# A change to a kernel

A Trainium2 kernel in raw Bass. Each change is traced through the code before it is run; then its result is given, and at the end why.

## The inputs

From the reference program:

~~~python
D_MODEL = 1024
BATCH = 1
SEQ = 1024
DEPTH = 1
DEC_BATCH = 8
DEC_SEQ = 8
PAST_LEN = 8192
PAGE_SIZE = 128
N_Q_HEADS = 8
N_KV_HEADS = 2
HEAD_DIM = 64
GQA_GROUP = N_Q_HEADS // N_KV_HEADS
ATT_WIDTH = N_Q_HEADS * HEAD_DIM
KV_WIDTH = N_KV_HEADS * HEAD_DIM
WINDOW = 128
ROPE_THETA = 500000.0
ROT_DIM = HEAD_DIM // 4
POOL_WINDOWS = (2, 4, 8, 16)
POOL_GROUPS = 4
POOL_WIDTH = D_MODEL - ATT_WIDTH
POOL_GROUP_DIM = POOL_WIDTH // POOL_GROUPS
POOL_STATE = 15
MIX_WIDTH = ATT_WIDTH + POOL_WIDTH
IN_WIDTH = ATT_WIDTH + 2 * KV_WIDTH + POOL_WIDTH
N_EXPERTS = 64
TOP_K = 8
N_EXPERT_GROUPS = 8
TOPK_GROUPS = 4
D_EXPERT = 256
D_SHARED = 256
ROUTED_SCALE = 2.5
EXPERT_BLOCK = 128
PLE_DIM = 256
EPS = 1e-6
kernel_name = 'hymba_swa_sink_pool_moe_ple_step'
_drawn_inputs = setup_inputs
def setup_inputs(seed: int = 0) -> dict:
    key = jax.random.key(seed)
    ks = jax.random.split(key, 32)
    def nrm(k, shape, scale):
        return jax.random.normal(k, shape, jnp.float32) * scale
    win = min(WINDOW, PAST_LEN)
    L = DEPTH
    return {
        'x_prompt': nrm(ks[0], (BATCH, SEQ, D_MODEL), 1.0),
        'x_sample': nrm(ks[1], (DEC_BATCH, DEC_SEQ, D_MODEL), 1.0),
        'cache_k': nrm(ks[2], (L, DEC_BATCH, win, N_KV_HEADS, HEAD_DIM), 1.0),
        'cache_v': nrm(ks[3], (L, DEC_BATCH, win, N_KV_HEADS, HEAD_DIM), 1.0),
        'state_pool': nrm(ks[4], (L, DEC_BATCH, POOL_STATE, POOL_WIDTH), 1.0),
        'p_prompt': nrm(ks[5], (L, BATCH, SEQ, PLE_DIM), 1.0),
        'p_sample': nrm(ks[6], (L, DEC_BATCH, DEC_SEQ, PLE_DIM), 1.0),
        'g_mix': 1.0 + nrm(ks[7], (L, D_MODEL), 0.02),
        'w_in': nrm(ks[8], (L, D_MODEL, IN_WIDTH), D_MODEL ** -0.5),
        'attn_sinks': nrm(ks[9], (L, N_Q_HEADS), 1.0),
        'w_pool': nrm(ks[10], (L, POOL_GROUPS, POOL_GROUP_DIM, POOL_GROUP_DIM), POOL_GROUP_DIM ** -0.5),
        'pool_scale': 1.0 + nrm(ks[11], (L, POOL_WIDTH), 0.1),
        'g_att_out': 1.0 + nrm(ks[12], (L, ATT_WIDTH), 0.02),
        'g_pool_out': 1.0 + nrm(ks[13], (L, POOL_WIDTH), 0.02),
        'w_out': nrm(ks[14], (L, MIX_WIDTH, D_MODEL), MIX_WIDTH ** -0.5),
        'g_ffn': 1.0 + nrm(ks[15], (L, D_MODEL), 0.02),
        'w_router': nrm(ks[16], (L, D_MODEL, N_EXPERTS), D_MODEL ** -0.5),
        'router_bias': nrm(ks[17], (L, N_EXPERTS), 0.01),
        'w_exp_gate': nrm(ks[18], (L, N_EXPERTS, D_MODEL, D_EXPERT), D_MODEL ** -0.5),
        'w_exp_up': nrm(ks[19], (L, N_EXPERTS, D_MODEL, D_EXPERT), D_MODEL ** -0.5),
        'w_exp_down': nrm(ks[20], (L, N_EXPERTS, D_EXPERT, D_MODEL), D_EXPERT ** -0.5),
        'w_sh_gate': nrm(ks[21], (L, D_MODEL, D_SHARED), D_MODEL ** -0.5),
        'w_sh_up': nrm(ks[22], (L, D_MODEL, D_SHARED), D_MODEL ** -0.5),
        'w_sh_down': nrm(ks[23], (L, D_SHARED, D_MODEL), D_SHARED ** -0.5),
        'g_ple': 1.0 + nrm(ks[24], (L, D_MODEL), 0.02),
        'w_ple_gate': nrm(ks[25], (L, D_MODEL, D_MODEL), D_MODEL ** -0.5),
        'w_ple_proj': nrm(ks[26], (L, PLE_DIM, D_MODEL), PLE_DIM ** -0.5),
        'g_final': 1.0 + nrm(ks[27], (D_MODEL,), 0.02),
    }
def setup_inputs(seed=0):
    import zlib
    import numpy as np
    out = dict(_drawn_inputs(seed))
    spreads = {}
    factors = {'g_ple': 154.406, 'g_final': 30.096}
    for name, (base, spread) in spreads.items():
        noise = np.random.default_rng([zlib.crc32(name.encode()), seed]).standard_normal(out[name].shape)
        drawn = base * np.exp(spread * noise) if base else spread * noise
        out[name] = jnp.asarray(drawn.astype(out[name].dtype))
    for name, factor in factors.items():
        out[name] = (out[name] * factor).astype(out[name].dtype)
    return out
~~~

## The kernel

This version passes the check below. Parts that the changes do not touch are left out, as marked.

~~~python
from contextlib import ExitStack
import numpy as np
import concourse.bass as bass
from concourse import mybir
F32 = mybir.dt.float32
F32R = mybir.dt.float32r
BF16 = mybir.dt.bfloat16
I32 = mybir.dt.int32
U32 = mybir.dt.uint32
ALU = mybir.AluOpType
ACT = mybir.ActivationFunctionType
AX = mybir.AxisListType
P = 128
D = 1024
SEQ = 1024
PROMPT_TILES = SEQ // P
SEQS = 8
STEPS = 8
NS = SEQS * STEPS
TILES = PROMPT_TILES + 1
SAMPLE = PROMPT_TILES
PAST = 8192
HEADS, KV_HEADS, HD = 8, 2, 64
GROUP = HEADS // KV_HEADS
ATT = HEADS * HD
KV = KV_HEADS * HD
POOL = D - ATT
IN_W = ATT + 2 * KV + POOL
K0, V0, U0 = ATT, ATT + KV, ATT + 2 * KV
WINDOW = 128
HALF = HD // 8
THETA = 500000.0
POOL_WINDOWS = (2, 4, 8, 16)
PG = len(POOL_WINDOWS)
PREFIX = 15
KC = D // P
E = 64
EG = 8
TOP = 8
TOP_GROUPS = 4
FE = 256
FC = FE // P
ROUTED_SCALE = 2.5
PLE = 256
# ... lines 45 to 51 stand in the diff
SPARE_ROW = OVER_ROW + (SEQ + NS) * TOP
Y_ROWS = SPARE_ROW + CAP
def after(eng, sem, value):
    if not (isinstance(value, int) and value <= 0):
        eng.wait_ge(sem, value)
def pool_after(pool, passed, sem, value):
    after(pool, sem, value)
    pool.sem_inc(passed, 1)
class Chain:
    def __init__(self, eng, sem):
        self.eng, self.sem, self.n = eng, sem, 0
    def did(self, ins):
        ins.then_inc(self.sem, 1)
        self.n += 1
    def wait(self):
        self.eng.wait_ge(self.sem, self.n)
    def clear(self):
        self.wait()
        self.eng.sem_clear(self.sem)
        self.n = 0
def rstd(own, pool, dst, src, width, half, ready):
    own.did(pool.tensor_scalar(dst, src, 1.0 / width, EPS, ALU.mult, ALU.add))
    own.wait()
    pool.tensor_tensor(dst, dst, half, ALU.pow).then_inc(ready, 1)
def build(nc, a, o, c):
    rows_dram = nc.dram_tensor("rows_dram", (TILES * P, D), F32, kind="Internal").ap()
    y_dram = nc.dram_tensor("y_dram", (Y_ROWS, D), F32, kind="Internal").ap()
    o_dram = nc.dram_tensor("o_dram", (4, P, HD), F32, kind="Internal").ap()
    with ExitStack() as ctx:
        def sb(name, shape, dt=F32):
            return ctx.enter_context(nc.sbuf_tensor(name, shape, dt))
        keep = dict(
            resid=sb("resid", [P, TILES, D]),
            ident=sb("ident", [P, P]),
            raw_g=sb("raw_g", [P, KC, FE]), raw_u=sb("raw_u", [P, KC, FE]), raw_d=sb("raw_d", [P, FC, D]),
            place=sb("place", [P, E + 2, TILES]),
            w8=sb("w8", [P, TILES, TOP]),
            slots=sb("slots", [P, TILES * TOP], I32),
# ... lines 90 to 94 left out
        router(nc, a, c, keep, rows_dram, y_dram)
        experts(nc, a, c, keep, rows_dram, y_dram)
        output(nc, a, o, keep, y_dram)
def mixer(nc, a, o, c, keep, o_dram):
    resid, ident = keep["resid"], keep["ident"]
    with ExitStack() as ctx:
        def sb(name, shape, dt=F32):
            return ctx.enter_context(nc.sbuf_tensor(name, shape, dt))
# ... lines 103 to 114 left out
        rope = sb("rope", [P, TILES, 2, HALF])
# ... lines 116 to 148 left out
        X = [ctx.enter_context(nc.psum_tensor(f"X{i}", [P, 512], F32)) for i in range(2)]
        Z = [ctx.enter_context(nc.psum_tensor(f"Z{i}", [P, 512], F32)) for i in range(2)]
        S = [ctx.enter_context(nc.psum_tensor(f"S{i}", [P, 512], F32)) for i in range(4)]
# ... lines 152 to 166 left out
        def _(sp):
            sp.dma_start(resid[:, 0, :], a["x_prompt"][0, 0:P, :]).then_inc(x0_ld, 16)
            sp.dma_start(g_mix[:], a["g_mix"][0:1, :].broadcast_to([P, D])).then_inc(c_ld, 16)
# ... lines 170 to 174 left out
            sp.dma_start(p_scale[:], a["pool_scale"][0:1, :].broadcast_to([P, POOL])).then_inc(c_ld, 16)
            sp.dma_start(sink[:], a["attn_sinks"][0:1, :].broadcast_to([P, HEADS])).then_inc(c_ld, 16)
            sp.dma_start(g_mid[:, 0:ATT], a["g_att_out"][0:1, :].broadcast_to([P, ATT])).then_inc(c_ld, 16)
            sp.dma_start(g_mid[:, ATT:D], a["g_pool_out"][0:1, :].broadcast_to([P, POOL])).then_inc(c_ld, 16)
# ... lines 179 to 187 left out
            for src, dst in ((a["cache_k"], o["k_sample"]), (a["cache_v"], o["v_sample"])):
                sp.dma_start(dst[0, :, 0:WINDOW - STEPS], src[0, :, STEPS:WINDOW]).then_inc(copied, 16)
# ... lines 190 to 202 left out
            sp.wait_ge(roped, TILES)
            sp.wait_ge(zk_ev, 2 * TILES)
# ... lines 205 to 213 left out
            sp.wait_ge(o_done, TILES)
            by_seq = o_dram.rearrange("(h g) (i j s) d -> h i g s j d", g=KV_HEADS, i=4, s=STEPS)
            for b in range(SEQS):
                for g in range(KV_HEADS):
                    dst = mix[b * STEPS:(b + 1) * STEPS, g * GROUP * HD:(g + 1) * GROUP * HD]
                    sp.dma_start(dst.rearrange("s (j d) -> s j d", d=HD), by_seq[b // 4, b % 4, g]).then_inc(o_back, 16)
# ... lines 220 to 223 left out
        def _(pool):
# ... lines 225 to 236 left out
            def norms(t, n):
# ... lines 238 to 241 left out
                own.clear()
# ... lines 243 to 383 left out
        def _(act):
            def square_sum(t, n, src):
                act.activation(junk[0:n, :], src, ACT.Square, accum_out=st[0:n, 0:1]).then_inc(sumsq, 1)
# ... lines 387 to 460 left out
        def _(dve):
            own = Chain(dve, dve_own)
            def norm_in(t, n, src):
                dve.wait_ge(rstd_ready, 2 * t + 1)
                dve.scalar_tensor_tensor(out=row[0:n, :].rearrange("p (k q) -> p q k", k=KC),
                                         in0=src.rearrange("p (q k) -> p q k", k=KC), scalar=st[0:n, 1:2],
# ... lines 467 to 472 left out
            def rotate(t, n):
# ... lines 474 to 481 left out
                cs = [rope[0:n, t, i:i + 1, :].broadcast_to([n, heads, HALF]) for i in range(2)]
# ... lines 483 to 487 left out
            def q_copy(t, n):
                dve.wait_ge(qk_tr, t + 1)
                dst, src = qT[:].rearrange("p j q -> p (j q)")[:, 0:GROUP * n], X[0][:, 0:GROUP * n]
                if n != P:
                    dst = dst.rearrange("p (b j s) -> p j b s", j=GROUP, s=STEPS)
                    src = src.rearrange("p (j b s) -> p j b s", j=GROUP, s=STEPS)
                dve.tensor_copy(dst, src).then_inc(qk_ev, 1)
# ... lines 495 to 521 left out
            def add_residual(t, n, dst):
                for half in range(2):
                    dve.wait_ge(proj_done, 2 * t + half + 1)
                    w = slice(half * 512, (half + 1) * 512)
                    dve.tensor_tensor(dst[:, w], Z[half][0:n, :], dst[:, w], ALU.add).then_inc(added, 1)
            def prompt_tile(t, mask):
# ... lines 528 to 531 left out
                for b in range(4):
                    dve.wait_ge(s_done, 4 * t + b + 1)
                    own.did(dve.scalar_tensor_tensor(
                        out=prob[:, 2 * b:2 * b + 2, :], in0=S[b][:].rearrange("p (h k) -> p h k", h=2), scalar=SCALE,
                        in1=amask[:, mask:mask + 1, :].broadcast_to([P, 2, 2 * P]), op0=ALU.mult, op1=ALU.add))
# ... lines 537 to 547 left out
                dve.tensor_tensor(mix[:, 0:ATT].rearrange("p (h d) -> p h d", d=HD),
                                  Z[0][:].rearrange("p (h d) -> p h d", d=HD),
                                  rden[:, :].rearrange("p (h q) -> p h q", q=1).broadcast_to([P, HEADS, HD]),
# ... lines 551 to 554 left out
                own.clear()
            def sample_tile(t):
# ... lines 557 to 568 left out
                own.did(dve.tensor_tensor(picked[:], pick[:], sink[:, :].rearrange("p (a h) -> p a h", a=1).broadcast_to(
# ... lines 570 to 579 left out
                own.wait()
                dve.tensor_scalar(m8[:, 1, 0:4], m8[:, 0, 0:4], -1.0, None, ALU.mult).then_inc(m_ready, 1)
                pool_scale(t, n)
                dve.wait_ge(pts_ev, 9)
                denominators(4)
                dve.wait_ge(o_done, t + 1)
                dve.tensor_tensor(o_s[:], Z[0][:, 0:4 * HD].rearrange("p (c d) -> p c d", c=4),
                                  rden[:, 0:4].rearrange("p (c q) -> p c q", q=1).broadcast_to([P, 4, HD]),
                                  ALU.mult).then_inc(os_ready, 1)
                dve.wait_ge(o_back, 16 * KV_HEADS * SEQS)
                mix_norm(t, n)
                col_copy(t, n, m_tr, m_ev)
                add_residual(t, n, resid[0:n, t, :])
            dve.wait_ge(x0_ld, 16)
            dve.wait_ge(c_ld, 16 * NCONST)
            prompt_tile(0, 0)
            with dve.Fori(1, PROMPT_TILES) as t:
                prompt_tile(t, 1)
            dve.wait_ge(zeroed, 4)
            sample_tile(SAMPLE)
def router(nc, a, c, keep, rows_dram, y_dram):
    resid, ident, place, w8, slots, rounds, y_row = (
        keep[n] for n in ("resid", "ident", "place", "w8", "slots", "rounds", "y_row"))
    LAST = TILES - 1
    with ExitStack() as ctx:
        def sb(name, shape, dt=F32):
            return ctx.enter_context(nc.sbuf_tensor(name, shape, dt))
        def sem(name):
            return ctx.enter_context(nc.semaphore(name))
        w_r = sb("w_r", [P, KC, E])
        s_gate = sb("s_gate", [P, KC, FE])
        s_up = sb("s_up", [P, KC, FE])
# ... lines 612 to 617 stand in the diff
        valid = sb("valid", [P, TILES])
        row = sb("row2", [P, D])
        colT = sb("colT2", [P, KC, P])
        junk = sb("junk2", [P, D], BF16)
        st = sb("st2", [P, 4])
        half = sb("half2", [P, 1])
        zero = sb("zero", [P, D])
        sg = sb("sg", [P, 3, 2 * P])
        hid = sb("hid", [P, FC, P])
        score = sb("score", [P, E])
        biased = sb("biased", [P, E])
        top2 = sb("top2", [P, EG, 8])
        grp = sb("grp", [P, EG])
        gv = sb("gv", [P, 8])
        gi = sb("gi", [P, 8], U32)
        gif = sb("gif", [P, 8])
        geq = sb("geq", [P, EG, TOP_GROUPS])
        pen = sb("pen", [P, EG])
        v8 = sb("v8", [P, 8])
        i8 = sb("i8", [P, 8], U32)
        idx8 = sb("idx8", [P, TILES, TOP])
        pos8 = sb("pos8", [P, TILES, TOP])
        hot = sb("hot", [P, TOP, E])
        prod = sb("prod", [P, TOP, E])
        maskf = sb("maskf", [P, E])
        maskb = sb("maskb", [P, E], BF16)
        sofar = sb("sofar", [P, E], BF16)
        pe_pos = sb("pe_pos", [P, E])
        sel8 = sb("sel8", [P, TOP])
        sums = sb("sums", [P, 2])
        tmp = sb("tmp", [P, 2, TILES * TOP])
        top = sb("top", [1, 2])
        cnt = sb("cnt", [1, 6, E])
        one_f = sb("one_f", [1, P])
        shift = sb("shift", [P, E])
        X = [ctx.enter_context(nc.psum_tensor(f"RX{i}", [P, 512], F32)) for i in range(2)]
        R, G, U, C = (ctx.enter_context(nc.psum_tensor(n, [P, 512], F32)) for n in ("RR", "RG", "RU", "RC"))
        Y = [ctx.enter_context(nc.psum_tensor(f"RY{i}", [P, 512], F32)) for i in range(2)]
        w_ld, sumsq, row_ready, row_st, x_tr, x_ev, r_done, g_done, u_done, e_ready, s_ready, h_ready, y_done = (
            sem(n) for n in ("w_ld2", "sumsq2", "row_ready", "row_st", "x_tr2", "x_ev2", "r_done", "g_done", "u_done",
                             "e_ready", "s_ready", "h_ready2", "y_done2"))
        y_added, mask_ready, placed, consts, count_done = (
            sem(n) for n in ("y_added", "mask_ready", "placed", "consts2", "count_done"))
        shift_ready, rounds_known, cleared = sem("shift_ready"), sem("rounds_known"), sem("cleared")
        dve_own, pool_own, rstd_ready = sem("dve_own_router"), sem("pool_own_router"), sem("rstd_ready2")
        block = ctx.enter_context(nc.Block())
        @block.sync
        def _(sp):
            for dst, src in ((g_ffn[:], a["g_ffn"][0:1, :].broadcast_to([P, D])),
                             (w_r[:], a["w_router"][0].rearrange("(p k) e -> p k e", k=KC)),
                             (s_gate[:], a["w_sh_gate"][0].rearrange("(p k) f -> p k f", k=KC)),
# ... lines 669 to 675 stand in the diff
            with sp.Fori(0, TILES) as t:
                at = sp.snap(t * P)
                sp.wait_ge(row_ready, t + 1)
                sp.dma_start(rows_dram[bass.ds(at, P)], row[:]).then_inc(row_st, 16)
            sp.wait_ge(row_st, 16 * TILES)
            sp.wait_ge(rounds_known, 1)
            n_rounds = sp.value_load(rounds[0:1, 0:1], min_val=1, max_val=ROUNDS)
            with sp.If(n_rounds > 1):
                whole = (Y_ROWS - OVER_ROW) // P
# ... lines 685 to 691 stand in the diff
            pool.memset(ones[:], 1.0).then_inc(consts, 1)
            pool.memset(sofar[:], 0.0).then_inc(consts, 1)
            pool.memset(place[:, E:E + 2, :], 0.0).then_inc(consts, 1)
            pool.memset(half[:], -0.5).then_inc(consts, 1)
            pool.memset(zero[:], 0.0).then_inc(consts, 1)
            pool.wait_ge(consts, 5)
            own = Chain(pool, pool_own)
            with pool.Fori(0, TILES) as t:
                pool_after(pool, keep["passed"], sumsq, t + 1)
                rstd(own, pool, st[:, 2:3], st[:, 0:1], D, half[:], rstd_ready)
                own.clear()
        @block.tensor
        def _(pe):
            def tile(t):
                pe.wait_ge(row_ready, t + 1)
                after(pe, x_ev, 2 * t)
                for b in range(2):
                    for k in range(4):
                        ins = pe.transpose(X[b][:, k * P:(k + 1) * P], row[:, (4 * b + k) * P:(4 * b + k + 1) * P],
                                           ident[:])
                    ins.then_inc(x_tr, 1)
                pe.wait_ge(x_ev, 2 * t + 2)
                after(pe, s_ready, t)
                for k in range(KC):
                    ins = pe.matmul(R[:, 0:E], colT[:, k, :], w_r[:, k, :], start=(k == 0), stop=(k == KC - 1))
                ins.then_inc(r_done, 1)
                after(pe, h_ready, t)
                for bank, w, done in ((G, s_gate, g_done), (U, s_up, u_done)):
                    for f in range(FC):
                        for k in range(KC):
                            ins = pe.matmul(bank[:, f * P:(f + 1) * P], w[:, k, f * P:(f + 1) * P], colT[:, k, :],
                                            start=(k == 0), stop=(k == KC - 1))
# ... lines 724 to 726 left out
                pe.matmul(C[:, 0:E], tri[:], maskb[:], start=True, stop=False)
# ... lines 728 to 736 left out
            pe.wait_ge(consts, 5)
            tile(0)
            with pe.Fori(1, TILES) as t:
                tile(t)
            pe.wait_ge(placed, TILES)
# ... lines 742 to 764 left out
        def _(dve):
# ... lines 766 to 773 left out
            def hot_sum(factor, dst):
                own.did(dve.tensor_tensor(prod[:], hot[:], factor.rearrange("p (a e) -> p a e", a=1).broadcast_to(
                    [P, TOP, E]), ALU.mult))
                own.wait()
                own.did(dve.tensor_reduce(dst, prod[:], AX.X, ALU.add))
                own.wait()
            def choose(t):
# ... lines 781 to 798 left out
                own.did(dve.tensor_tensor(
                    geq[:], iota_e[:, 0:EG].rearrange("p (g k) -> p g k", k=1).broadcast_to([P, EG, TOP_GROUPS]),
                    gif[:, 0:TOP_GROUPS].rearrange("p (a k) -> p a k", a=1).broadcast_to([P, EG, TOP_GROUPS]),
# ... lines 802 to 807 left out
                own.did(dve.tensor_tensor(
                    biased[:].rearrange("p (g e) -> p g e", g=EG), biased[:].rearrange("p (g e) -> p g e", g=EG),
                    pen[:].rearrange("p (g e) -> p g e", e=1).broadcast_to([P, EG, E // EG]), ALU.add))
# ... lines 811 to 817 left out
                own.did(dve.tensor_tensor(
                    hot[:], iota_e[:].rearrange("p (a e) -> p a e", a=1).broadcast_to([P, TOP, E]),
                    idx8[:, t, :].rearrange("p (k e) -> p k e", e=1).broadcast_to([P, TOP, E]), ALU.is_equal))
# ... lines 821 to 823 left out
                own.did(dve.tensor_scalar(maskf[:], maskf[:], valid[:, bass.ds(t, 1)], None, ALU.mult))
# ... lines 825 to 835 left out
                dve.wait_ge(count_done, t + 1)
                own.did(dve.scalar_tensor_tensor(out=pe_pos[:], in0=C[:, 0:E], scalar=1.0, in1=maskf[:],
                                                 op0=ALU.add, op1=ALU.mult))
                own.wait()
                own.did(dve.tensor_copy(place[:, 0:E, t], pe_pos[:]))
                own.did(dve.tensor_tensor(sofar[:], sofar[:], maskf[:], ALU.add))
                hot_sum(pe_pos[:], pos8[:, t, :])
                own.wait()
                dve.tensor_copy(sums[:, 0:1], sums[:, 1:2]).then_inc(placed, 1)
            def shared(t):
                dve.wait_ge(e_ready, 2 * t + 2)
                own.did(dve.tensor_scalar(sg[:, 1, :], sg[:, 0, :], 1.0, None, ALU.add))
                own.wait()
                own.did(dve.reciprocal(sg[:, 2, :], sg[:, 1, :]))
                own.wait()
                own.did(dve.tensor_tensor(sg[:, 1, :], sg[:, 2, :], G[:, 0:FC * P], ALU.mult))
                own.wait()
                dve.wait_ge(u_done, t + 1)
                dve.tensor_tensor(hid[:].rearrange("p f q -> p (f q)"), sg[:, 1, :], U[:, 0:FC * P],
                                  ALU.mult).then_inc(h_ready, 1)
            def tile(t, then):
                dve.wait_ge(x_tr, 2 * t + 2)
                dve.tensor_copy(colT[:, 4:8, :], X[1][:].rearrange("p (k q) -> p k q", k=4)).then_inc(x_ev, 1)
                choose(t)
                shared(t)
                then()
                weights(t)
                places(t)
                for half in range(2):
                    dve.wait_ge(y_done, 2 * t + half + 1)
                    w = slice(half * 512, (half + 1) * 512)
                    dve.tensor_tensor(resid[:, t, w], Y[half][:], resid[:, t, w], ALU.add).then_inc(y_added, 1)
# ... lines 868 to 873 stand in the diff
                tile(t, lambda: norm(t + 1))
            tile(LAST, lambda: None)
            count, more, upto, first, flag, base = (cnt[:, i, :] for i in range(6))
            dve.wait_ge(count_done, TILES + 1)
            own.did(dve.tensor_copy(count, C[0:1, 0:E]))
            own.did(dve.memset(one_f[:], 1.0))
            own.wait()
            own.did(dve.tensor_reduce(top[:, 0:1], count, AX.X, ALU.max))
            own.did(dve.tensor_scalar(more, count, CAP + 0.5, None, ALU.is_gt))
            own.did(dve.memset(top[:, 1:2], 1.0))
            own.wait()
            own.did(dve.tensor_scalar(tmp[0:1, 0, 0:1], top[:, 0:1], CAP + 0.5, None, ALU.is_gt))
            for r in range(2, ROUNDS):
                own.wait()
                own.did(dve.tensor_tensor(top[:, 1:2], top[:, 1:2], tmp[0:1, 0, 0:1], ALU.add))
                own.did(dve.tensor_scalar(flag, count, r * CAP + 0.5, None, ALU.is_gt))
                own.wait()
                own.did(dve.tensor_scalar(tmp[0:1, 0, 0:1], top[:, 0:1], r * CAP + 0.5, None, ALU.is_gt))
                own.did(dve.tensor_tensor(more, more, flag, ALU.add))
            own.wait()
            own.did(dve.tensor_tensor(top[:, 1:2], top[:, 1:2], tmp[0:1, 0, 0:1], ALU.add))
            own.did(dve.tensor_tensor_scan(upto, one_f[:, 0:E], more, 0.0, ALU.mult, ALU.add))
            own.wait()
            dve.tensor_copy(rounds[:], top[:, 1:2]).then_inc(rounds_known, 1)
            own.did(dve.tensor_tensor(first, upto, more, ALU.subtract))
            own.wait()
            own.did(dve.tensor_scalar(first, first, float(CAP), float(OVER_ROW - SPARE_ROW), ALU.mult, ALU.add))
            own.did(dve.tensor_scalar(y_row[:, 0:E], iota_e[0:1, :], float(CAP), None, ALU.mult))
            own.wait()
            for r in range(1, ROUNDS):
                own.did(dve.tensor_scalar(flag, more, r - 0.5, None, ALU.is_gt))
                own.did(dve.tensor_scalar(base, first, float((r - 1) * CAP), None, ALU.add))
# ... lines 906 to 910 left out
            own.did(dve.scalar_tensor_tensor(out=base, in0=iota_e[0:1, :], scalar=-float(CAP), in1=first,
                                             op0=ALU.mult, op1=ALU.add))
            own.wait()
            dve.tensor_scalar(base, base, float(SPARE_ROW - CAP), None, ALU.add).then_inc(shift_ready, 1)
            dve.wait_ge(count_done, TILES + 2)
            own.did(dve.tensor_copy(shift[:], C[:, 0:E]))
            row_of = tmp[:, 0, :]
            own.did(dve.scalar_tensor_tensor(out=row_of, in0=idx8[:].rearrange("p t k -> p (t k)"), scalar=float(CAP),
# ... lines 919 to 921 left out
            own.clear()
            dve.wait_ge(rounds_known, 1)
            n_rounds = dve.value_load(rounds[0:1, 0:1], min_val=1, max_val=ROUNDS)
            with dve.If(n_rounds > 1):
                for t in range(TILES):
                    own.did(dve.tensor_tensor(
                        hot[:], iota_e[:].rearrange("p (a e) -> p a e", a=1).broadcast_to([P, TOP, E]),
                        idx8[:, t, :].rearrange("p (k e) -> p k e", e=1).broadcast_to([P, TOP, E]), ALU.is_equal))
                    own.wait()
                    hot_sum(shift[:], sel8[:])
                    own.did(dve.tensor_scalar(v8[:], pos8[:, t, :], CAP + 0.5, None, ALU.is_gt))
                    own.wait()
                    own.did(dve.tensor_tensor(sel8[:], sel8[:], v8[:], ALU.mult))
                    own.wait()
                    own.did(dve.tensor_tensor(row_of[:, t * TOP:(t + 1) * TOP], row_of[:, t * TOP:(t + 1) * TOP],
                                              sel8[:], ALU.add))
                own.clear()
            own.did(dve.tensor_tensor(
                tmp[:, 1, :].rearrange("p (t k) -> p t k", k=TOP), row_of.rearrange("p (t k) -> p t k", k=TOP),
                valid[:].rearrange("p (t k) -> p t k", k=1).broadcast_to([P, TILES, TOP]), ALU.mult))
            own.wait()
            own.did(dve.tensor_copy(slots[:], tmp[:, 1, :]))
            own.wait()
def experts(nc, a, c, keep, rows_dram, y_dram):
    ident, place, rounds, y_row = (keep[n] for n in ("ident", "place", "rounds", "y_row"))
    raw = dict(g=keep["raw_g"], u=keep["raw_u"], d=keep["raw_d"])
    ld = dict(g=keep["g_ld"], u=keep["u_ld"], d=keep["d_ld"])
    with ExitStack() as ctx:
        def sb(name, shape, dt=F32):
            return ctx.enter_context(nc.sbuf_tensor(name, shape, dt))
        def sem(name):
            return ctx.enter_context(nc.semaphore(name))
        hi = {m: sb(f"hi_{m}", list(raw[m].shape), F32R) for m in "gud"}
        lo = {m: sb(f"lo_{m}", list(raw[m].shape), F32R) for m in "gud"}
        x_hi = sb("x_hi", [P, KC, CAP], F32R)
        x_lo = sb("x_lo", [P, KC, CAP], F32R)
        h_hi = sb("h_hi", [P, FC, CAP], F32R)
        h_lo = sb("h_lo", [P, FC, CAP], F32R)
        rows = sb("rows", [P, 2, D])
        y = sb("y", [P, 2, D])
        sig = sb("sig", [P, FC, CAP])
# ... lines 963 to 969 stand in the diff
        GU = [ctx.enter_context(nc.psum_tensor(f"GU{i}", [P, 512], F32)) for i in range(2)]
        T = [ctx.enter_context(nc.psum_tensor(f"T{i}", [P, 512], F32)) for i in range(3)]
        Y = [ctx.enter_context(nc.psum_tensor(f"Y{i}", [P, 512], F32)) for i in range(2)]
        L = ctx.enter_context(nc.psum_tensor("L", [P, 512], F32))
        hi_set = {m: sem(f"hi_set_{m}") for m in "gud"}
        lo_set = {m: sem(f"lo_set_{m}") for m in "gud"}
        consts, hot_ready, l_done, idx_ready, rows_ld, x_tr, x_hi_ev, x_lo_ev = (
            sem(n) for n in ("consts3", "hot_ready", "l_done", "idx_ready", "rows_ld", "x_tr3", "x_hi_ev", "x_lo_ev"))
        g_used, gu_done, sig_ready, h_ready, y_done, y_ev, y_st = (
            sem(n) for n in ("g_used", "gu_done", "sig_ready", "h_ready3", "y_done3", "y_ev", "y_st"))
        act_passed = sem("act_passed")
        dve_own, pool_on = sem("dve_own_experts"), sem("pool_on")
        NJ = E + 1
        NL = E + 2
        block = ctx.enter_context(nc.Block())
        def each_round(eng, body):
            n = eng.value_load(rounds[0:1, 0:1], min_val=1, max_val=ROUNDS)
            with eng.Fori(0, n) as r:
                body(r)
        @block.sync
        def _(sp):
            def load(e, m):
                for name, w in (("g", "w_exp_gate"), ("u", "w_exp_up"), ("d", "w_exp_down")):
                    src = a[w][0][bass.ds(e, 1)]
                    src = (src.rearrange("e (f p) d -> p (e f) d", p=P) if name == "d" else
# ... lines 995 to 1002 stand in the diff
                    load(e, r * E + n)
                load(0, r * E + (E - 1))
            each_round(sp, one_round)
        @block.gpsimd
        def _(pool):
            pool.memset(hot[:, :, CAP:2 * P], 0.0).then_inc(pool_on, 1)
            def one_round(r):
                with pool.Fori(0, NL) as k:
                    pool_after(pool, keep["passed"], idx_ready, r * NL + k + 2)
                    pool_after(pool, keep["passed"], x_tr, 4 * (r * NJ + k) + 1)
                    for b in range(2):
                        pool.indirect_dma_start(
                            out=rows[0:BLK[b], b, :], out_offset=None, in_=rows_dram[:, :],
                            in_offset=bass.IndirectOffsetOnAxis(ap=idx[0:BLK[b], b:b + 1], axis=0),
                        ).then_inc(rows_ld, 16)
                pool_after(pool, keep["passed"], rows_ld, 32 * NL * r + 32 * NL)
            each_round(pool, one_round)
        @block.tensor
        def _(pe):
            def three(out, lhs, rhs, first, last):
                for i, (x, w) in enumerate(((0, 0), (0, 1), (1, 0))):
                    ins = pe.matmul(out, lhs[x], rhs[w], start=first and i == 0, stop=last and i == 2)
                return ins
            def make_list(j):
                pe.wait_ge(hot_ready, j + 1)
                pe.wait_ge(idx_ready, j + 1)
                for b in range(2):
                    for t in range(TILES):
                        ins = pe.matmul(L[:, 2 * b:2 * b + 2], hot[:, t, b * P:(b + 1) * P], tok[:, t, :],
                                        start=(t == 0), stop=(t == TILES - 1))
                ins.then_inc(l_done, 1)
            def transposes(j, gathered):
                pe.wait_ge(rows_ld, 32 * gathered)
                for i in range(4):
                    bank = T[i % 3]
                    pe.wait_ge(x_lo_ev, 4 * j + 1 + (1 if i == 3 else 0))
                    for k in range(2):
                        for b in range(2):
                            ins = pe.transpose(bank[:, k * CAP + b * P:k * CAP + b * P + BLK[b]],
# ... lines 1042 to 1044 left out
            def gate_up(m):
                for mat, off in (("g", 0), ("u", CAP)):
                    pe.wait_ge(lo_set[mat], m + 1)
                    for f in range(FC):
                        for k in range(KC):
                            w = slice(f * P, (f + 1) * P)
                            ins = three(GU[f][:, off:off + CAP], (hi[mat][:, k, w], lo[mat][:, k, w]),
# ... lines 1052 to 1069 left out
            pe.wait_ge(consts, 16)
            pe.wait_ge(pool_on, 1)
            def one_round(r):
                make_list(r * NL)
                transposes(r * NJ, r * NL + 1)
                make_list(r * NL + 1)
                with pe.Fori(0, E) as n:
                    pe.wait_ge(x_lo_ev, 4 * (r * NJ + n) + 5)
                    gate_up(r * E + n)
                    transposes(r * NJ + n + 1, r * NL + n + 2)
                    make_list(r * NL + n + 2)
# ... lines 1081 to 1083 left out
        def _(act):
# ... lines 1085 to 1090 left out
            def x_parts(j):
                for i in range(4):
                    act.wait_ge(x_tr, 4 * j + i + 2)
                    act.activation(x_hi[:, 2 * i:2 * i + 2, :], T[i % 3][:, 0:2 * CAP].rearrange(
# ... lines 1095 to 1105 left out
            def store(first, m, b):
                at = act.snap(first + b * P)
                act.wait_ge(y_ev, 4 * m + 2 * b + 4)
                act.dma_start(y_dram[bass.ds(at, BLK[b])], y[0:BLK[b], b, :]).then_inc(y_st, 16)
            def one_round(r):
                x_parts(r * NJ)
                with act.Fori(0, E) as n:
# ... lines 1113 to 1118 left out
                    for f in range(FC):
                        act.wait_ge(gu_done, 2 * m + f + 1)
                        act.activation(sig[:, f, :], GU[f][:, 0:CAP], ACT.Sigmoid).then_inc(sig_ready, 1)
# ... lines 1122 to 1124 left out
                    act.wait_ge(y_st, 32 * m + 16)
# ... lines 1126 to 1133 left out
                act.wait_ge(y_st, 32 * E * r + 32 * E + 16)
# ... lines 1135 to 1137 left out
        def _(dve):
# ... lines 1139 to 1143 left out
            def one_hot(j, e):
                dve.wait_ge(l_done, j + 1)
                dve.tensor_tensor(hot[:, :, 0:CAP],
                                  iota1[:].rearrange("p (a s) -> p a s", a=1).broadcast_to([P, TILES, CAP]),
                                  place[:, e, :].rearrange("p (t a) -> p t a", a=1).broadcast_to([P, TILES, CAP])
                                  if isinstance(e, int) else
                                  place[:, bass.ds(e, 1), :].rearrange("p a t -> p t a").broadcast_to(
                                      [P, TILES, CAP]),
                                  ALU.is_equal).then_inc(hot_ready, 1)
            def to_index(j):
                dve.wait_ge(l_done, j + 2)
                own.did(dve.tensor_reduce(idx_f[:], L[:, 0:4].rearrange("p (b a) -> p b a", a=2), AX.X, ALU.add))
                own.wait()
                dve.tensor_copy(idx[:], idx_f[:]).then_inc(idx_ready, 1)
            def x_parts(j):
                for i in range(4):
                    w = slice(2 * i, 2 * i + 2)
                    dve.wait_ge(x_hi_ev, 4 * j + i + 1)
                    dve.tensor_tensor(x_lo[:, w, :], T[i % 3][:, 0:2 * CAP].rearrange("p (k q) -> p k q", k=2),
                                      x_hi[:, w, :].bitcast(F32), ALU.subtract).then_inc(x_lo_ev, 1)
            def hidden(m, f):
                dve.wait_ge(sig_ready, 2 * m + f + 1)
                own.did(dve.tensor_tensor(h1[:, f, :], sig[:, f, :], GU[f][:, 0:CAP], ALU.mult))
                own.wait()
                own.did(dve.tensor_tensor(h2[:, f, :], h1[:, f, :], GU[f][:, CAP:2 * CAP], ALU.mult))
                own.wait()
                own.did(dve.tensor_copy(h_hi[:, f, :], h2[:, f, :]))
                own.wait()
                dve.tensor_tensor(h_lo[:, f, :], h2[:, f, :], h_hi[:, f, :].bitcast(F32),
                                  ALU.subtract).then_inc(h_ready, 1)
            dve.sem_inc(l_done, 1)
            dve.sem_inc(idx_ready, 1)
            dve.sem_inc(x_lo_ev, 1)
# ... lines 1177 to 1182 stand in the diff
                one_hot(r * NL, 0)
                to_index(r * NL)
                one_hot(r * NL + 1, 1)
                x_parts(r * NJ)
                to_index(r * NL + 1)
                own.clear()
                with dve.Fori(0, E) as n:
                    m = r * E + n
                    one_hot(r * NL + n + 2, dve.snap(n + 2))
                    split_lo("g", m + 1)
                    hidden(m, 0)
                    hidden(m, 1)
                    x_parts(r * NJ + n + 1)
                    split_lo("u", m + 1)
# ... lines 1197 to 1202 stand in the diff
def output(nc, a, o, keep, y_dram):
    resid, ident, w8, slots = (keep[n] for n in ("resid", "ident", "w8", "slots"))
    LAST = TILES - 1
    with ExitStack() as ctx:
        def sb(name, shape, dt=F32):
            return ctx.enter_context(nc.sbuf_tensor(name, shape, dt))
        def sem(name):
            return ctx.enter_context(nc.semaphore(name))
        w_gate = sb("w_gate", [P, KC, D])
        w_proj = sb("w_proj", [P, PLE // P, D])
        ple = sb("ple", [P, TILES, PLE])
        g_ple = sb("g_ple", [P, D])
        g_fin = sb("g_fin", [P, D])
        yk = sb("yk", [P, TOP, D])
        idx = sb("idx_k", [P, TOP], I32)
        wk = sb("wk", [P, TOP])
        ple_t = sb("ple_t", [P, PLE])
        row = sb("row4", [P, D])
        colT = sb("colT4", [P, KC, P])
        pT = sb("pT", [P, PLE // P, P])
        gate = sb("gate", [P, D])
        inj = sb("inj", [P, D])
        out = sb("out", [P, D])
        junk = sb("junk4", [P, D], BF16)
        st = sb("st4", [P, 8])
        half = sb("half4", [P, 1])
        X = [ctx.enter_context(nc.psum_tensor(f"OX{i}", [P, 512], F32)) for i in range(2)]
        XP = ctx.enter_context(nc.psum_tensor("OXP", [P, 512], F32))
        J = [ctx.enter_context(nc.psum_tensor(f"OJ{i}", [P, 512], F32)) for i in range(2)]
        G = [ctx.enter_context(nc.psum_tensor(f"OG{i}", [P, 512], F32)) for i in range(2)]
        w_ld, zeroed, idx_ready, wk_ready, added, sumsq, row_ready, x_tr, x_ev = (
            sem(n) for n in ("w_ld4", "zeroed4", "idx_ready4", "wk_ready", "added4", "sumsq4", "row_ready4", "x_tr4",
# ... lines 1235 to 1243 left out
        def _(sp):
            sp.dma_start(g_ple[:], a["g_ple"][0:1, :].broadcast_to([P, D])).then_inc(w_ld, 16)
# ... lines 1246 to 1250 left out
            sp.dma_start(g_fin[:], a["g_final"].rearrange("(a d) -> a d", a=1).broadcast_to([P, D])).then_inc(w_ld, 16)
# ... lines 1252 to 1255 left out
            sp.wait_ge(out_ready, TILES)
            sp.dma_start(o["y_sample"].rearrange("b s d -> (b s) d"), out[0:NS, :]).then_inc(out_st, 16)
            sp.wait_ge(out_st, 16 * TILES)
        @block.gpsimd
        def _(pool):
# ... lines 1261 to 1263 left out
            def tile(t):
# ... lines 1265 to 1268 left out
                for several, table in ((n_rounds < 2, y_dram[0:OVER_ROW, :]), (n_rounds > 1, y_dram[:, :])):
# ... lines 1270 to 1283 left out
            def norm_out(t):
                pool_after(pool, keep["passed"], fin_sq, t + 1)
                rstd(own, pool, st[:, 5:6], st[:, 4:5], D, half[:], fin_ready)
                own.clear()
            tile(0)
            norm_in(0)
            own.clear()
# ... lines 1291 to 1296 left out
        def _(pe):
# ... lines 1298 to 1326 left out
            with pe.Fori(1, TILES) as t:
# ... lines 1328 to 1351 left out
        def _(dve):
# ... lines 1353 to 1367 left out
            def tile(t, then):
# ... lines 1369 to 1382 left out
                own.clear()
# ... lines 1384 to 1394 left out
def constants():
    c = {}
    f = np.float32
    inv = np.power(f(THETA), -np.arange(HALF, dtype=f) * f(2.0) / f(2 * HALF)).astype(f)
    pos = np.zeros((TILES, P), f)
    pos[:PROMPT_TILES] = np.arange(SEQ).reshape(PROMPT_TILES, P)
    pos[SAMPLE, :NS] = PAST + np.arange(NS) % STEPS
    ang = (pos[:, :, None] * inv[None, None, :]).astype(f)
    c["rope"] = np.stack([np.cos(ang), np.sin(ang)], axis=2).transpose(1, 0, 2, 3).astype(f)
    q, k = np.arange(P)[:, None], np.arange(2 * P)[None, :]
    later = (k >= q) & (k <= q + P)
    c["amask"] = np.where(np.stack([later & (k >= P), later], axis=1), f(0), f(NEG)).astype(f)
    rows = np.arange(P)
    i, s = rows // 32, rows % STEPS
    sm = np.full((P, 2, P + NS), NEG, f)
    for h in range(2):
        sm[:, h, :P][np.arange(P)[None, :] >= s[:, None]] = 0
        kb, ks = np.arange(NS) // STEPS, np.arange(NS) % STEPS
        sm[:, h, P:][(kb[None, :] == (4 * h + i)[:, None]) & (ks[None, :] <= s[:, None])] = 0
    c["smask"] = sm
    pick = np.zeros((P, KV_HEADS, HEADS), f)
    for g in range(KV_HEADS):
        pick[rows, g, GROUP * g + (rows % 32) // STEPS] = 1
    c["pick"] = pick
    pm = np.zeros((P, 3, PG, P), f)
    src, dst = np.arange(P)[:, None], np.arange(P)[None, :]
    for g, w in enumerate(POOL_WINDOWS):
        inside = (src <= dst) & (src > dst - w)
        pm[:, 0, g] = inside / np.minimum(dst + 1, w) - (src == dst)
        pm[:, 1, g] = inside / w - (src == dst)
        pm[:, 2, g] = (src - P > dst - w) / w
    c["pmat"] = pm.astype(f)
    ps = np.zeros((P, 2, PG, NS), f)
    db, ds_ = np.arange(NS) // STEPS, np.arange(NS) % STEPS
    nb, nstep = np.arange(NS) // STEPS, np.arange(NS) % STEPS
    sb_, sr = np.arange(SEQS * PREFIX) // PREFIX, np.arange(SEQS * PREFIX) % PREFIX - PREFIX
    for g, w in enumerate(POOL_WINDOWS):
        same = nb[:, None] == db[None, :]
# ... lines 1433 to 1450 stand in the diff
    "k_prompt": (1, 1, WINDOW, KV_HEADS, HD), "v_prompt": (1, 1, WINDOW, KV_HEADS, HD),
    "pool_prompt": (1, 1, PREFIX, POOL),
    "k_sample": (1, SEQS, WINDOW, KV_HEADS, HD), "v_sample": (1, SEQS, WINDOW, KV_HEADS, HD),
    "pool_sample": (1, SEQS, PREFIX, POOL),
}
def kernel(**inputs):
    import concourse.bacc as bacc
    from concourse.bass_utils import run_bass_kernel_spmd as run
    nc = bacc.Bacc("TRN2", target_bir_lowering=False, num_devices=1)
    arrays = {}
    def declare(prefix, named):
        aps = {}
        for name, x in named.items():
            x = np.ascontiguousarray(x)
            arrays[f"{prefix}_{name}"] = x
            aps[name] = nc.dram_tensor(f"{prefix}_{name}", x.shape, mybir.dt.from_np(x.dtype),
                                       kind="ExternalInput").ap()
        return aps
    a = declare("in", inputs)
    c = declare("const", constants())
    o = {name: nc.dram_tensor(f"out_{name}", shape, F32, kind="ExternalOutput").ap() for name, shape in OUTS.items()}
    build(nc, a, o, c)
    r = run(nc, [arrays], core_ids=[0]).results[0]
    return tuple(r[f"out_{name}"] for name in OUTS)
~~~

## The check

Each version is built for the chip and then run in the instruction-level simulator with its race detector on. The run must end, and the outputs must be finite and agree with the reference within bounds. A version can fail by a data race, a semaphore race, a deadlock, NaN or inf, wrong values, a read of memory that it has not written, or a refusal by the build. The simulator fills memory that was never written with NaN and refuses most reads of bytes that still belong to an earlier tile.

## Change 1, to the kernel above

~~~diff
--- before.py
+++ after.py
@@ -45,7 +45,7 @@
 EPS = 1e-6
 SCALE = HD ** -0.5
 NEG = -1e30
-CAP = 212
+CAP = 140
 ROUNDS = -(-(SEQ + NS) // CAP)
 BLK = (P, CAP - P)
 OVER_ROW = E * CAP
@@ -612,6 +612,7 @@
         s_down = sb("s_down", [P, FC, D])
         g_ffn = sb("g_ffn", [P, D])
         bias = sb("bias", [P, E])
+        tri_f = sb("tri_f", [P, P])
         tri = sb("tri", [P, P], BF16)
         ones = sb("ones", [P, P], BF16)
         iota_e = sb("iota_e", [P, E])
@@ -669,7 +670,7 @@
                              (s_up[:], a["w_sh_up"][0].rearrange("(p k) f -> p k f", k=KC)),
                              (s_down[:], a["w_sh_down"][0].rearrange("(f p) d -> p f d", p=P)),
                              (bias[:], a["router_bias"][0:1, :].broadcast_to([P, E])),
-                             (tri[:], c["tri"]), (iota_e[:], c["iota_e"]), (valid[:], c["valid"])):
+                             (tri_f[:], c["tri"]), (iota_e[:], c["iota_e"]), (valid[:], c["valid"])):
                 sp.dma_start(dst, src).then_inc(w_ld, 16)
             sp.dma_start(keep["raw_d"][:], a["w_exp_down"][0, 0].rearrange("(f p) d -> p f d", p=P)).then_inc(
                 keep["d_ld"], 16)
@@ -685,7 +686,8 @@
                 with sp.Fori(0, whole) as i:
                     at = sp.snap(i * P + OVER_ROW)
                     sp.dma_start(y_dram[bass.ds(at, P)], zero[:]).then_inc(cleared, 16)
-                sp.dma_start(y_dram[Y_ROWS - P:Y_ROWS], zero[:]).then_inc(cleared, 16)
+                rest = Y_ROWS - OVER_ROW - whole * P
+                sp.dma_start(y_dram[Y_ROWS - rest:Y_ROWS], zero[0:rest, :]).then_inc(cleared, 16)
                 sp.wait_ge(cleared, 16 * whole + 16)
         @block.gpsimd
         def _(pool):
@@ -868,6 +870,8 @@
                 own.clear()
             dve.wait_ge(w_ld, 16 * 9)
             dve.wait_ge(consts, 5)
+            own.did(dve.tensor_copy(tri[:], tri_f[:]))
+            own.wait()
             norm(0)
             tile(0, lambda: norm(1))
             with dve.Fori(1, LAST) as t:
@@ -963,7 +967,9 @@
         h1 = sb("h1", [P, FC, CAP])
         h2 = sb("h2", [P, FC, CAP])
         hot = sb("hot_slots", [P, TILES, 2 * P], BF16)
+        iota1_f = sb("iota1_f", [P, CAP])
         iota1 = sb("iota1", [P, CAP], BF16)
+        tok_f = sb("tok_f", [P, TILES, 2])
         tok = sb("tok", [P, TILES, 2], BF16)
         idx = sb("idx", [P, 2], I32)
         idx_f = sb("idx_f", [P, 2])
@@ -995,8 +1001,8 @@
                            src.rearrange("e (p k) f -> p (e k) f", k=KC))
                     sp.wait_ge(lo_set[name], m + 1)
                     sp.dma_start(raw[name][:], src).then_inc(ld[name], 16)
-            sp.dma_start(iota1[:], c["iota1"]).then_inc(y_st, 16)
-            sp.dma_start(tok[:], c["tok"]).then_inc(consts, 16)
+            sp.dma_start(iota1_f[:], c["iota1"]).then_inc(y_st, 16)
+            sp.dma_start(tok_f[:], c["tok"]).then_inc(consts, 16)
             def one_round(r):
                 with sp.Fori(0, E - 1) as n:
                     e = sp.snap(n + 1)
@@ -1177,6 +1183,9 @@
             dve.sem_inc(y_ev, 1)
             dve.wait_ge(consts, 16)
             dve.wait_ge(y_st, 16)
+            own.did(dve.tensor_copy(iota1[:], iota1_f[:]))
+            own.did(dve.tensor_copy(tok[:], tok_f[:]))
+            own.clear()
             for name in "gud":
                 split_lo(name, 0)
             def one_round(r):
@@ -1197,6 +1206,7 @@
                     to_index(r * NL + n + 2)
                     split_lo("d", m + 1)
                     own.clear()
+                dve.wait_ge(rows_ld, 32 * NL * r + 32 * NL)
                 own.did(dve.tensor_scalar(place[:], place[:], -float(CAP), None, ALU.add))
                 own.clear()
             each_round(dve, one_round)
@@ -1433,18 +1443,16 @@
         ps[:NS, 0, g] = (same & (nstep[:, None] <= ds_) & (nstep[:, None] > ds_ - w)) / w - np.eye(NS)
         ps[:SEQS * PREFIX, 1, g] = ((sb_[:, None] == db[None, :]) & (sr[:, None] > ds_ - w)) / w
     c["pmat_s"] = ps.astype(f)
-    import ml_dtypes
-    bf = ml_dtypes.bfloat16
-    c["tri"] = (src < dst).astype(bf)
+    c["tri"] = (src < dst).astype(f)
     c["iota_e"] = np.broadcast_to(np.arange(E, dtype=f), (P, E)).copy()
     v = np.ones((P, TILES), f)
     v[NS:, SAMPLE] = 0
     c["valid"] = v
-    c["iota1"] = np.broadcast_to(np.arange(1, CAP + 1), (P, CAP)).astype(bf)
+    c["iota1"] = np.broadcast_to(np.arange(1, CAP + 1), (P, CAP)).astype(f)
     tok = np.zeros((P, TILES, 2))
     tok[:, :, 0] = np.arange(P)[:, None]
     tok[:, :, 1] = P * np.arange(TILES)[None, :]
-    c["tok"] = tok.astype(bf)
+    c["tok"] = tok.astype(f)
     return c
 OUTS = {
     "y_prompt": (1, SEQ, D), "y_sample": (SEQS, STEPS, D),
~~~

### Trace

1. The diff, hunk by hunk.
- `CAP` 212 to 140: moves `ROUNDS`, `BLK`, `OVER_ROW`, `Y_ROWS` and every shape that holds `CAP`.
- Router: new SBUF tensor `tri_f` [128,128] fp32.
- Router SP: `c["tri"]` lands in `tri_f`, still on `w_ld`.
- Router SP: the last clearing DMA covers `rest` rows of `y_dram` from `zero[0:rest, :]`, on `cleared`.
- Router DVE: copy of `tri_f` into `tri`, through `own`.
- Experts: new `iota1_f` [128,140] and `tok_f` [128,9,2], fp32.
- Experts SP: loads go to `iota1_f` (`y_st`) and `tok_f` (`consts`).
- Experts DVE: copies into `iota1` and `tok`, then `own.clear()`.
- Experts DVE: new wait on `rows_ld` at the end of a round.
- `constants()`: `tri`, `iota1`, `tok` become fp32.

2. Constants. Tokens: 1024 + 64 = 1088. Before: `ROUNDS` = 6, `BLK` = (128, 84). After: `ROUNDS` = ceil(1088/140) = 8, `BLK` = (128, 12), `OVER_ROW` = 8960, `SPARE_ROW` = 8960 + 8704 = 17664, `Y_ROWS` = 17804. A `GU` or `T` bank uses 2 × 140 = 280 of 512 columns. The experts' tensors shrink; the router grows by 512 bytes per partition.

3. How many rounds run? The mean load per expert is 8704 / 64 = 136. At `CAP` = 212 the largest count may well stay below the cap, giving one round. At 140 the largest of 64 counts exceeds the cap almost surely, so `n_rounds` is at least 2. The `If(n_rounds > 1)` blocks and round r = 1 therefore run, possibly for the first time under this check.

4. Clearing DMAs. `whole` = 8844 // 128 = 69, `rest` = 8844 − 8832 = 12. Trip 0 writes rows 8960 to 9087, trip 68 writes 17664 to 17791, the tail writes 17792 to 17803. The old tail `Y_ROWS - P:Y_ROWS` overlapped trip 68; the new one is disjoint. 70 DMAs give 1120 = 16 × 69 + 16, matching the wait. Is the read of `zero` ordered after Pool's memset? SP waits `row_ready`, raised by DVE after `dve.wait_ge(consts, 5)`. That chain closes it.

5. `tri`. The copy follows `dve.wait_ge(w_ld, 16 * 9)`; the tuple still holds nine DMAs. PE reads `tri` in `pe.matmul(C[:, 0:E], tri[:], maskb[:], ...)`, after `pe.wait_ge(row_ready, t + 1)`. `norm(0)` stands after the copy's `own.wait()`. The increment of `row_ready` is in left-out lines; with it in `norm`, the copy is complete first. fp32 to bf16 on DVE in SBUF is legal, and 0 and 1 are exact.

6. `iota1`. Writer: the DVE copy after `dve.wait_ge(y_st, 16)`. Reader: `one_hot` on DVE, after `own.clear()`, which waits for both copies. At that point only the `iota1_f` load has raised `y_st`. Values 1 to 140 are exact in bf16.

7. `tok`. PE used to be ordered after the writer by `pe.wait_ge(consts, 16)`; that wait now covers only `tok_f`. Does PE read `tok` before the copy? `make_list(0)` begins with `pe.wait_ge(hot_ready, j + 1)`, value 1. That increment rides on `one_hot(0, 0)`, issued after `own.clear()` has waited for the copy. Values 0 to 127 and 128 × t up to 1024 are exact. Ordered.

8. The new wait. NL = 66; each trip of Pool's loop adds 32 to `rows_ld`. Round 0 ends at 2112, the value `32 * NL * r + 32 * NL`. Can it hang? Pool's last trip k = 65 needs `idx_ready` ≥ 67 and `x_tr` ≥ 4 × 65 + 1 = 261. DVE gives 1 + 66 = 67 with `to_index(65)` at n = 63. PE runs NJ = 65 calls of `transposes` with four steps each, 260; the waits `4 * j + i + 2` in ACT's `x_parts` imply a first increment of 1 in left-out lines, giving 261. Both arrive without DVE passing the new wait. No later gather can fill the count, since round 1 needs `idx_ready` ≥ 68 from DVE.

9. What does that wait protect? `to_index(66)` writes `idx` at the start of round 1, while gather 65 read it. The new wait has that gather complete. Inside a round, `to_index(n + 2)` follows `x_parts(n + 1)`, which follows `transposes` waiting on `rows_ld` ≥ 32 × (n + 2), gather n + 1. Exception: `to_index(1)` follows `x_parts(r * NJ)`, which follows gather 0. `idx` is safe.

10. PE's waits on `rows_ld` in round 1. `transposes(65, 67)` waits 32 × 67 = 2144: 2112 plus gather k = 0. Could gather k = 1 fill it? It needs `x_tr` ≥ 4 × 66 + 1 = 265, raised only by that call. Clean.

11. `rows` across the boundary. Gather 65 of round 0 and gather 0 of round 1 both write `rows`. Between them stands `pool_after(pool, keep["passed"], rows_ld, 32 * NL * r + 32 * NL)`, a completion wait. Gather 65 itself waits for transposes 64 through `x_tr` ≥ 261. Both writes are ordered.

12. `hot`, `L`, `place` across the boundary. `one_hot(66, 0)` waits `l_done` ≥ 67, the completion of `make_list(65)`. `make_list(66)` waits `hot_ready` ≥ 67 and `idx_ready` ≥ 67, so `to_index(65)` has read `L`. Is the in-place `tensor_scalar(place[:], ...)` ordered after the last `one_hot(65)` read? `to_index(65)` waits `l_done` ≥ 67, which follows `hot_ready` ≥ 66, the completion of that read. The following `own.clear()` orders the write before the next `one_hot`.

13. Weights across the boundary. SP: `load(e, r * E + n)` for n = 0 to 62, then `load(0, r * E + 63)` waits `lo_set` ≥ 64 and reloads expert 0 for m = 64. DVE's `split_lo(.., m + 1)` at m = 63 consumes it. In round 1, n = 0, `gate_up(64)` waits `lo_set` ≥ 65 and `x_lo_ev` ≥ 4 × 65 + 5 = 265 = 1 + 4 × 66. The counts agree.

14. Overflow rows. `more` counts extra rounds per expert; the sum of `more` × 140 is below 8704, so extra blocks end before `SPARE_ROW`. `base` = `first` − e × CAP + `SPARE_ROW` − CAP turns row e × CAP + pos − 1 into `OVER_ROW` + offset + pos − 1 − CAP for pos > CAP. That is the row round 1 stores at slot pos − 140. All values are exact in fp32.

15. Spare rows. Experts with no overflow store to `SPARE_ROW` in round 1, several times over rows 17664 to 17803. Are those DMAs ordered? The printed `act.wait_ge(y_st, 32 * m + 16)` waits for all stores of earlier experts (16 from the `iota1_f` load plus 32 per expert), which the reuse of `y` needs anyway. The two stores of one expert cover 128 and 12 disjoint rows. The order of the calls to `store` lies in left-out lines.

16. `sofar` is bf16 and is added per partition, at most 9, which is exact. The gather in `output` over `y_dram[:, :]` sees rows cleared or stored, step 4. Its body is left out.

17. Weighing. No printed line gives a certain fault. The diff removes an overlapping DRAM write and adds the `idx` wait, both needed once two rounds run. The riskiest new access is PE's read of `tok`, closed by `pe.wait_ge(hot_ready, j + 1)` behind `own.clear()`. The remaining risk is a race in the second-round code of ACT and `output`, partly left out. The forecast is a pass.

Verdict before the run: it passes the check (chance of passing: 66 in 100).

### Result

The version passed the check.

## Why change 1 passed

A near version failed with a data race:

~~~text
RaceCondition: Single-core race (core 0)
WRITE(idx) without proper synchronization with prior op READ(idx) that updates rows_ld to 2096, but this WRITE only waited on rows_ld >= 2080.
Prior Instruction I-2010 :  PL DMACopy out=[dt.float32@rows_set:[[2048, 128], [1, 1024]]] in=[dt.float32@rows_dram_set:[[1024, 1152], [1, 1024]], dt.int32@idx_set:[[2, 128], [1, 1]], R[Pool_last_index_2008]] queue=qPoolDynamic mode=Copy oob_is_err=True cce_op=AluOpType.bypass single_packet=False ant_dge_precooked=False  update:S[rows_ld]+=16
[cut]
~~~

From that version to this one:

~~~diff
--- before.py
+++ after.py
@@ -1207,4 +1207,5 @@
                     split_lo("d", m + 1)
                     own.clear()
+                dve.wait_ge(rows_ld, 32 * NL * r + 32 * NL)
                 own.did(dve.tensor_scalar(place[:], place[:], -float(CAP), None, ALU.add))
                 own.clear()
~~~

With `CAP` = 140 the mean load is 8704 / 64 = 136, so a second round very likely runs. The weakest place is `idx` at the round boundary. Gather k = 65 reads `idx`, and `transposes` consumes only gathers 0 to 64, so no PE wait covers it. DVE's last order on `rows_ld` comes through `x_parts(64)` and `transposes(64, 65)`: 32 × 65 = 2080. That is the value in the near version's message, where WRITE(idx) races I-2010, whose completion takes `rows_ld` to 2096. Gather 65 waits for `to_index(65)` through `idx_ready` ≥ 67, so the next write of `idx` in the printed code is `to_index(66)`. The shape [1, 1024] × 128 rows and 2080 + 16 fit block b = 0 of gather 65.

The added `dve.wait_ge(rows_ld, 32 * NL * r + 32 * NL)` waits for 2112, both blocks. Round 1's gathers cannot fill that count, because they need `idx_ready` ≥ 68 from DVE.

The rule comes from the Trainium skill, "DMA: Bandwidth & Descriptors": the ordering a kernel has on a DMA is its full completion increment. Pool's `pool_after(pool, keep["passed"], rows_ld, ...)` holds only Pool. At `CAP` = 212 the same lines likely ran one round, so `idx` was never rewritten after gather 65. Behaviour on a chip: not run.

The trace in hindsight. Steps 8 and 9 decided it: the wait reaches 2112 without a hang, and it completes gather 65 before `to_index(66)` rewrites `idx`. The near version's message names that hazard. 

Steps 5, 8, 15 and 16 rested on left-out lines: the `row_ready` increment, a first increment of `x_tr`, the order of `store`, and the gather in `output`. Step 3 was an estimate; in the near version a write to `idx` follows the gather that takes `rows_ld` to 2096, which shows that round 1 ran. The pass settles step 17's doubt about second-round ACT and `output` code for the simulator. Step 17 ranked `tok` as the riskiest access; the near run points to `idx`.

To carry over. When a smaller capacity makes a runtime loop run a second round, check each buffer that the round's last DMA reads, here the index tile of an indirect gather. The engine that rewrites such an index tile must be ordered after that gather's full completion count; a wait on the issuing engine alone does not do that.
